# A change to a kernel

A Trainium2 kernel in Tile. Each change is traced through the code before it is run; then its result is given, and at the end why.

## The inputs

From the reference program:

~~~python
D_MODEL = 1024
BATCH = 1
SEQ = 1024
DEPTH = 2
MIX_WIDTH = D_MODEL
ATT_WIDTH = MIX_WIDTH // 2
FOURIER_WIDTH = MIX_WIDTH - ATT_WIDTH
N_HEADS = 8
HEAD_DIM = ATT_WIDTH // (2 * N_HEADS)
V_HEAD_DIM = 2 * HEAD_DIM
N_FGROUPS = 4
FGROUP_DIM = FOURIER_WIDTH // N_FGROUPS
IN_COLS = 3 * ATT_WIDTH + FOURIER_WIDTH
D_FF = ((8 * D_MODEL + 3 * 256 - 1) // (3 * 256)) * 256
Q_BLOCK = 128
LN_EPS = 1e-5
SUBLN_EPS = 1e-5
ALPHA = (2.0 * DEPTH) ** 0.25
BETA = (8.0 * DEPTH) ** -0.25
LAMBDA_STD = 0.1
kernel_name = 'hymba_diffattn_fnet_deepnorm_encoder'
_drawn_inputs = setup_inputs
def setup_inputs(seed: int = 0) -> dict:
    key = jax.random.key(seed)
    ks = jax.random.split(key, 16)
    f32 = jnp.float32
    nrm = lambda k, shape: jax.random.normal(k, shape, f32)
    return {
        'x': nrm(ks[0], (BATCH, SEQ, D_MODEL)),
        'ln_in_g': 1.0 + 0.01 * nrm(ks[1], (D_MODEL,)),
        'ln_in_b': 0.01 * nrm(ks[2], (D_MODEL,)),
        'w_in': nrm(ks[3], (DEPTH, D_MODEL, IN_COLS)) * D_MODEL ** -0.5,
        'lam_params': LAMBDA_STD * nrm(ks[4], (DEPTH, 4, HEAD_DIM)),
        'subln_g': 1.0 + 0.01 * nrm(ks[5], (DEPTH, V_HEAD_DIM)),
        'w_f': nrm(ks[6], (DEPTH, N_FGROUPS, FGROUP_DIM, FGROUP_DIM)) * FGROUP_DIM ** -0.5,
        'b_f': 0.01 * nrm(ks[7], (DEPTH, FOURIER_WIDTH)),
        'w_o': nrm(ks[8], (DEPTH, MIX_WIDTH, D_MODEL)) * (MIX_WIDTH ** -0.5 * BETA),
        'ln1_g': 1.0 + 0.01 * nrm(ks[9], (DEPTH, D_MODEL)),
        'ln1_b': 0.01 * nrm(ks[10], (DEPTH, D_MODEL)),
        'w_gu': nrm(ks[11], (DEPTH, D_MODEL, 2 * D_FF)) * D_MODEL ** -0.5,
        'w_down': nrm(ks[12], (DEPTH, D_FF, D_MODEL)) * (D_FF ** -0.5 * BETA),
        'ln2_g': 1.0 + 0.01 * nrm(ks[13], (DEPTH, D_MODEL)),
        'ln2_b': 0.01 * nrm(ks[14], (DEPTH, D_MODEL)),
    }
def setup_inputs(seed=0):
    import zlib
    import numpy as np
    out = dict(_drawn_inputs(seed))
    spreads = {}
    factors = {'ln_in_g': 4.741,
     'ln_in_b': 2.824,
     'lam_params': 4.736,
     'subln_g': 35.763,
     'b_f': 33.919,
     'ln1_g': 3.685,
     'ln1_b': 3.479,
     'ln2_g': 3.815,
     'ln2_b': 3.603}
    for name, (base, spread) in spreads.items():
        noise = np.random.default_rng([zlib.crc32(name.encode()), seed]).standard_normal(out[name].shape)
        drawn = base * np.exp(spread * noise) if base else spread * noise
        out[name] = __import__('jax').numpy.asarray(drawn.astype(out[name].dtype))
    for name, factor in factors.items():
        out[name] = (out[name] * factor).astype(out[name].dtype)
    return out
~~~

## The kernel

This version passes the check below.

~~~python
import itertools
import math
from contextlib import ExitStack
import numpy as np
import concourse.bass as bass
import concourse.tile as tile
from concourse import mybir
from concourse.masks import make_identity
from concourse._compat import with_exitstack
F32 = mybir.dt.float32
F16 = mybir.dt.float16
F32R = mybir.dt.float32r
AF = mybir.ActivationFunctionType
ALU = mybir.AluOpType
AX = mybir.AxisListType
P = 128
S = 1024
D = 1024
DEPTH = 2
NT = S // P
ND = D // P
ATT = 512
NH = 8
HD = 32
VD = 64
NG = 4
DFF = 2816
NF = DFF // P
QW = 2
TILES = [4, 5, 6, 7, 0, 1, 2, 3]
HOLD = 5
OFF = [(5, 4), (5, 4), (5, 4), (2, 1)]
GROUPS = [1] + [2] * 9 + [3]
LOOK = 4
ALPHA = (2.0 * DEPTH) ** 0.25
EPS = 1e-5
LAM_INIT = [0.8 - 0.6 * math.exp(-0.3 * l) for l in range(DEPTH)]
BIG = 3.0e38
def f32(t):
    return t.bitcast(F32)
@with_exitstack
def encoder(ctx: ExitStack, tc: tile.TileContext, x, ln_in_g, ln_in_b, w_in, lam_params, subln_g,
            w_f, b_f, w_o, ln1_g, ln1_b, w_gu, w_down, ln2_g, ln2_b, dist_c, dft_c, grp_c, qsc_c, out):
    nc = tc.nc
    sb = ctx.enter_context(tc.tile_pool(name="sb", bufs=1))
    ps = ctx.enter_context(tc.tile_pool(name="ps", bufs=1, space=bass.MemoryType.PSUM))
    dr = ctx.enter_context(tc.tile_pool(name="dr", bufs=1, space=bass.MemoryType.DRAM))
    BUFS = {"v": 8, "stk": 4, "stq": 4, "aT": 6, "E": 6, "raw": 4, "w": 2, "st": 2, "su": 2, "on": 3, "dist": 1, "ot": 1}
    cnt = [0]
    def nm(s):
        cnt[0] += 1
        return f"{s}_{cnt[0]}"
    swap = [0]
    def blk(tag, shape=(P, 1024), dt=F32):
        if tag == "s":
            swap[0] ^= 1
            tag = ("su", "st")[swap[0]]
        return sb.tile(list(shape), dt, tag=tag, name=nm(tag), bufs=BUFS[tag])
    def small(shape, tag, bufs, dt=F32):
        return sb.tile(list(shape), dt, tag=tag, name=nm(tag), bufs=bufs)
    alt = [0]
    def bank(tag=None):
        if tag is None:
            alt[0] ^= 1
            tag = ("mm", "tr")[alt[0]]
        return ps.tile([P, 512], F32, tag=tag, name=nm(tag), bufs=2)
    def dbank():
        return ps.tile([P, 1024], F32, tag="S", name=nm("S"), bufs=2)
    def load(o, i):
        nc.sync.dma_start(out=o, in_=i)
    ident = sb.tile([P, P], F32, tag="ident", name="ident")
    make_identity(nc, ident)
    zero = sb.tile([P, 2], F32, tag="zero", name="zero")
    nc.gpsimd.memset(zero, 0.0)
    mhalf = sb.tile([P, 1], F32, tag="mhalf", name="mhalf")
    nc.gpsimd.memset(mhalf, -0.5)
    qsc = sb.tile([P, NH // 2], F32, tag="qsc", name="qsc")
    load(qsc, qsc_c)
    bfT = sb.tile([P, DEPTH, NG], F32, tag="bfT", name="bfT")
    subg = sb.tile([P, DEPTH], F32, tag="subg", name="subg")
    nlam = sb.tile([P, DEPTH], F32, tag="nlam", name="nlam")
    lams = sb.tile([P, DEPTH, 2], F32, tag="lams", name="lams")
    hTh = sb.tile([P, ND, S], F32R, tag="hTh", name="hTh")
    hTl = sb.tile([P, ND, S], F32R, tag="hTl", name="hTl")
    h_dram = dr.tile([NT, P, D], F32, tag="h_dram", name="h_dram")
    u_dram = dr.tile([NG, P, S], F32, tag="u_dram", name="u_dram")
    a_dram = dr.tile([NH, P, ATT], F32, tag="a_dram", name="a_dram")
    def split(hi, lo, src, hi_eng, lo_eng):
        if hi_eng is nc.scalar:
            nc.scalar.copy(hi, src)
        else:
            hi_eng.tensor_copy(out=hi, in_=src)
        lo_eng.tensor_tensor(out=lo, in0=src, in1=f32(hi), op=ALU.subtract)
    def mm3(o, ah, al, bh, bl, start, stop):
        nc.tensor.matmul(o, ah, bh, start=start, stop=False)
        nc.tensor.matmul(o, ah, bl, start=False, stop=False)
        return nc.tensor.matmul(o, al, bh, start=False, stop=stop)
    def load_params():
        lamp = blk("raw", (P, DEPTH, 4 * HD))
        lamm = blk("raw", (P, DEPTH, 2, HD))
        for l in range(DEPTH):
            load(bfT[:, l, :], b_f[l].rearrange("(g p) -> p g", p=P))
            for half in range(2):
                load(subg[half * VD:(half + 1) * VD, l:l + 1], subln_g[l].rearrange("(d o) -> d o", o=1))
            load(lamp[:, l, :], lam_params[l].rearrange("a d -> (a d)").partition_broadcast(P))
        lv = lamp.rearrange("p l (a b d) -> p l a b d", a=2, b=2)
        for l in range(DEPTH):
            nc.vector.tensor_tensor(out=lamm[:, l], in0=lv[:, l, :, 0, :], in1=lv[:, l, :, 1, :], op=ALU.mult)
            nc.vector.tensor_reduce(out=lams[:, l, :], in_=lamm[:, l], op=ALU.add, axis=AX.X)
            nc.scalar.activation(lams[:, l, :], lams[:, l, :], AF.Exp)
            nc.vector.tensor_tensor(out=nlam[:, l:l + 1], in0=lams[:, l, 1:2], in1=lams[:, l, 0:1], op=ALU.subtract)
            nc.vector.tensor_scalar_add(nlam[:, l:l + 1], nlam[:, l:l + 1], -LAM_INIT[l])
            nc.vector.tensor_scalar_mul(subg[:, l:l + 1], subg[:, l:l + 1], 1.0 - LAM_INIT[l])
    def load_dist():
        dist = blk("dist", (P, 2048), F16)
        for c in range(4):
            t = blk("raw", (P, 480))
            load(t, dist_c[:, c * 480:(c + 1) * 480])
            nc.vector.tensor_copy(out=dist[:, c * 480:(c + 1) * 480], in_=t)
        return dist
    def load_ln(g, b):
        t = [blk("E"), blk("E")]
        load(t[0], g.partition_broadcast(P))
        load(t[1], b.partition_broadcast(P))
        return t
    def layer_norm(r, gb, eng=None):
        st = small([P, 2, 6], "bst", 4)
        for k in range(2):
            nc.vector.bn_stats(out=st[:, k, :], in_=r[:, k * 512:(k + 1) * 512])
        mv = small([P, 4], "bmv", 4)
        nc.vector.bn_aggr(out=mv[:, 0:2], in_=st)
        rs, nmr = mv[:, 2:3], mv[:, 3:4]
        nc.vector.tensor_scalar_add(rs, mv[:, 1:2], EPS)
        nc.gpsimd.tensor_tensor(out=rs, in0=rs, in1=mhalf, op=ALU.pow)
        nc.vector.scalar_tensor_tensor(out=nmr, in0=mv[:, 0:1], scalar=-1.0, in1=rs, op0=ALU.mult, op1=ALU.mult)
        nc.scalar.activation(r, r, AF.Identity, bias=nmr, scale=rs)
        nc.vector.tensor_tensor(out=r, in0=r, in1=gb[0], op=ALU.mult)
        (eng or nc.gpsimd).tensor_tensor(out=r, in0=r, in1=gb[1], op=ALU.add)
    def transpose_in(r, i):
        for half in range(2):
            pt = bank("tr").rearrange("p (a b) -> p a b", a=4)
            for j in range(4):
                c = (half * 4 + j) * P
                nc.tensor.transpose(pt[:, j, :], r[:, c:c + P], ident)
            hi = hTh[:, half * 4:half * 4 + 4, i * P:(i + 1) * P]
            lo = hTl[:, half * 4:half * 4 + 4, i * P:(i + 1) * P]
            split(hi, lo, pt, nc.scalar, nc.vector)
    VH = 256
    def load_v(l):
        ts = []
        for k in range(4):
            t = blk("E", (P, 2, 2, VH), F32R)
            raw = blk("raw", (P, 2, VH))
            load(raw, w_in[l, k * 256:(k + 1) * 256, 2 * ATT:2 * ATT + VH].rearrange("(a p) c -> p a c", p=P))
            split(t[:, 0], t[:, 1], raw, nc.scalar, nc.vector if k % 2 else nc.gpsimd)
            ts.append(t)
        return ts
    def proj_v(i, ws):
        o = bank()[:, 0:VH]
        sl = slice(i * P, (i + 1) * P)
        for dt in range(ND):
            w = ws[dt // 2]
            mm3(o, hTh[:, dt, sl], hTl[:, dt, sl], w[:, 0, dt % 2, :], w[:, 1, dt % 2, :], dt == 0, dt == ND - 1)
        t = blk("v", (P, 4, 4, VD), F32R)
        src = o.rearrange("p (a b d) -> p a b d", a=2, b=2)
        split(t[:, 0:2, 0::3, :], t[:, 0:2, 1:3, :], src, nc.scalar, nc.vector)
        return t
    def load_w128(l, c0, tag="w"):
        wh = blk(tag, (P, ND, P), F32R)
        wl = blk(tag, (P, ND, P), F32R)
        for part in range(2):
            raw = blk("raw", (P, 4, P))
            load(raw, w_in[l, part * 512:part * 512 + 512, c0:c0 + P].rearrange("(a p) c -> p a c", p=P))
            split(wh[:, part * 4:part * 4 + 4, :], wl[:, part * 4:part * 4 + 4, :], raw, nc.scalar, nc.gpsimd)
        return wh, wl
    def proj_t(wh, wl, half, o):
        sl = slice(half * 512, half * 512 + 512)
        for dt in range(ND):
            mm3(o, wh[:, dt, :], wl[:, dt, :], hTh[:, dt, sl], hTl[:, dt, sl], dt == 0, dt == ND - 1)
            if dt < ND - 1:
                yield
    def proj_qk(l, pair, stacks):
        srcs = []
        for qk in range(2):
            wh, wl = load_w128(l, qk * ATT + pair * P, "aT" if pair == 0 and qk else "w")
            hi = blk("s", (P, S), F32R)
            lo = blk("s", (P, S), F32R)
            for half in range(2):
                o = bank("mm")
                sl = slice(half * 512, half * 512 + 512)
                yield from proj_t(wh, wl, half, o)
                if qk == 0:
                    sc = qsc[:, pair:pair + 1]
                    nc.scalar.activation(hi[:, sl], o, AF.Copy, scale=sc)
                    nc.vector.scalar_tensor_tensor(out=lo[:, sl], in0=o, scalar=sc, in1=f32(hi[:, sl]),
                                                   op0=ALU.mult, op1=ALU.subtract)
                else:
                    split(hi[:, sl], lo[:, sl], o, nc.scalar, nc.vector)
                if half == 0 or qk == 0:
                    yield
            srcs.append((hi, hi, lo, lo) if qk == 0 else (hi, lo, hi, lo))
        for c in range(4):
            for qk in range(2):
                t = blk(("stk", "stq")[qk], (P, S), F32R)
                for j in range(4):
                    load(f32(t[j * HD:(j + 1) * HD, :]), f32(srcs[qk][j][c * HD:(c + 1) * HD, :]))
                stacks[qk].append(t)
        yield
    def proj_vt(l, pair, vs):
        wh, wl = load_w128(l, 2 * ATT + pair * P)
        for half in range(2):
            o = bank("mm")
            yield from proj_t(wh, wl, half, o)
            t = blk("raw", (P, 512))
            nc.scalar.copy(t, o)
            yield
            pt = bank("mm").rearrange("p (a b d) -> p a b d", a=4, b=2)
            for j in range(4):
                nc.tensor.transpose(pt[:, j], t[:, j * P:(j + 1) * P], ident)
            for j in range(4):
                v = vs[half * 4 + j]
                split(v[:, pair, 0::3, :], v[:, pair, 1:3, :], pt[:, j], nc.scalar, nc.vector)
    def proj_u(l, g):
        wh, wl = load_w128(l, 3 * ATT + g * P)
        for half in range(2):
            o = bank("mm")
            yield from proj_t(wh, wl, half, o)
            t = blk("raw", (P, 512))
            nc.scalar.copy(t, o)
            load(u_dram[g][:, half * 512:half * 512 + 512], t)
            yield
    anchor = [None]
    def step(gen):
        with tc.issue_after(anchor[0].ins):
            next(gen, None)
    def scores(blk_, c):
        h, qt, stacks = blk_["h"], blk_["qt"], blk_["stacks"]
        qs, ks = stacks[0][(h % 2) * 2 + c], stacks[1][(h % 2) * 2 + c]
        s = dbank()
        for half in range(2):
            anchor[0] = nc.tensor.matmul(s[:, half * 512:half * 512 + 512], qs[:, qt * P:qt * P + P],
                                         ks[:, half * 512:half * 512 + 512], start=True, stop=True)
        blk_["s"].append(s)
    def bias_min(blk_, c):
        h, qt, s = blk_["h"], blk_["qt"], blk_["s"][c]
        mn = small([P, 1], "mn", 8)
        e = blk("E")
        nc.vector.tensor_tensor_reduce(
            out=e, in0=s, in1=blk_["dist"][:, 896 - P * qt:896 - P * qt + S], op0=ALU.add, op1=ALU.min,
            scale=2.0 ** -(h + 1), scalar=BIG, accum_out=mn)
        blk_["mn"].append(mn)
        blk_["e"].append(e)
    def expo(blk_, c):
        if c == 0:
            blk_["z"] = small([P, 2], "z", 8)
        e = blk_["e"][c]
        nc.scalar.activation(e, e, AF.Exp, bias=blk_["mn"][c], scale=-1.0, accum_out=blk_["z"][:, c:c + 1])
    def combine(blk_):
        z, es, n = blk_["z"], blk_["e"], blk_["n"]
        rho = small([P, 1], "rho", 6)
        nc.vector.reciprocal(rho, z[:, 1:2])
        nc.vector.scalar_tensor_tensor(out=rho, in0=z[:, 0:1], scalar=nlam[:, blk_["l"]:blk_["l"] + 1], in1=rho,
                                       op0=ALU.mult, op1=ALU.mult)
        z2 = blk_["head"]["z2"][:, blk_["qt"]:blk_["qt"] + 1]
        nc.gpsimd.tensor_tensor(out=z2, in0=z[:, 0:1], in1=z[:, 0:1], op=ALU.mult)
        if n % OFF[n // 16][0] < OFF[n // 16][1]:
            nc.gpsimd.tensor_scalar(out=es[1], in0=es[1], scalar1=rho, scalar2=1.0, op0=ALU.mult, op1=ALU.mult)
            nc.gpsimd.tensor_tensor(out=es[0], in0=es[0], in1=es[1], op=ALU.add)
        else:
            nc.vector.scalar_tensor_tensor(out=es[0], in0=es[1], scalar=rho, in1=es[0], op0=ALU.mult, op1=ALU.add)
    def transpose_a(blk_, kh):
        pt = bank("tr").rearrange("p (a b) -> p a b", a=4)
        for j in range(4):
            c0 = (kh * 4 + j) * P
            anchor[0] = nc.tensor.transpose(pt[:, j, :], blk_["e"][0][:, c0:c0 + P], ident)
        blk_["pt"].append(pt)
    def evac_hi(blk_, kh):
        grp, qq = blk_["grp"], blk_["n"] % QW
        if qq == 0:
            grp["aT"].append([blk("aT", (P, 4, QW * P), F32R) for _ in range(2)])
        nc.scalar.copy(grp["aT"][kh][0][:, :, qq * P:qq * P + P], blk_["pt"][kh])
    def evac_lo(blk_, kh):
        qs = slice((blk_["n"] % QW) * P, (blk_["n"] % QW) * P + P)
        hi, lo = blk_["grp"]["aT"][kh]
        nc.vector.tensor_tensor(out=lo[:, :, qs], in0=blk_["pt"][kh], in1=f32(hi[:, :, qs]), op=ALU.subtract)
    def attn_v(blk_, kh):
        grp, h = blk_["grp"], blk_["h"]
        if kh == 0:
            grp["o"] = bank("mm")
        o = grp["o"][:, :QW * P]
        for kt in range(kh * 4, kh * 4 + 4):
            vt = blk_["vs"][kt].rearrange("p a b d -> p (a b d)")[:, h * P:(h + 1) * P]
            for part in range(2):
                nc.tensor.matmul(o, vt, grp["aT"][kh][part][:, kt % 4, :], start=(kt == 0 and part == 0),
                                 stop=(kt == NT - 1 and part == 1))
    def evac_o(blk_):
        grp = blk_["grp"]
        grp["ot"] = blk_["ot"][:, (blk_["n"] // QW) % 2, :]
        nc.scalar.copy(grp["ot"], grp["o"][:, :QW * P])
    def transpose_o(blk_):
        grp = blk_["grp"]
        grp["po"] = bank("mm").rearrange("p (a b) -> p a b", a=4)
        for qq in range(QW):
            nc.tensor.transpose(grp["po"][:, qq, :], grp["ot"][:, qq * P:qq * P + P], ident)
    def fold_o(blk_):
        pt, hd = blk_["grp"]["po"], blk_["head"]
        if "onat" not in hd:
            full = blk("on", (P, NT + 1, VD))
            hd["full"], hd["onat"] = full, full[:, 1:, :]
            if blk_["h"] == NH - 1:
                nc.gpsimd.memset(full[:, 0, :], 0.0)
        q0 = blk_["qt"] - (QW - 1)
        dst = hd["onat"][:, q0:q0 + QW, :]
        nc.scalar.copy(dst, pt[:, 0:QW, VD:2 * VD])
        nc.vector.tensor_tensor(out=dst, in0=pt[:, 0:QW, 0:VD], in1=dst, op=ALU.add)
    def norm_a(hd, q0, n):
        onat = hd["onat"][:, q0:q0 + n, :]
        sq = blk("on", (P, n, VD))
        nc.gpsimd.tensor_tensor(out=sq, in0=onat, in1=onat, op=ALU.mult)
        rs = small([P, n], "rs", 2)
        nc.vector.tensor_reduce(out=rs, in_=sq, op=ALU.add, axis=AX.X)
        nc.vector.tensor_scalar_mul(rs, rs, 1.0 / VD)
        nc.vector.scalar_tensor_tensor(out=rs, in0=hd["z2"][:, q0:q0 + n], scalar=EPS, in1=rs, op0=ALU.mult,
                                       op1=ALU.add)
        nc.gpsimd.tensor_tensor(out=rs, in0=rs, in1=mhalf.broadcast_to([P, n]), op=ALU.pow)
        nc.vector.tensor_tensor(out=onat, in0=onat, in1=rs.unsqueeze(2).broadcast_to([P, n, VD]), op=ALU.mult)
    def emit_half(l, h, hd, half):
        rows = slice((h % 2) * VD, (h % 2) * VD + VD)
        pt = bank("tr")
        for j in range(4):
            k = half * 4 + j
            if h % 2 == 0:
                nc.tensor.transpose(pt[rows, j * P:(j + 1) * P], hd["onat"][:, k, :], ident)
            else:
                win = hd["full"].rearrange("p k d -> p (k d)")[:, k * VD:(k + 2) * VD]
                nc.tensor.transpose(pt[:, j * P:(j + 1) * P], win, ident)
        g = subg[rows, l:l + 1]
        sl = slice(half * 512, half * 512 + 512)
        nc.scalar.activation(hTh[rows, h // 2, sl], pt[rows, :], AF.Copy, scale=g)
        nc.vector.scalar_tensor_tensor(out=hTl[rows, h // 2, sl], in0=pt[rows, :], scalar=g,
                                       in1=f32(hTh[rows, h // 2, sl]), op0=ALU.mult, op1=ALU.subtract)
    def reload(l, pair):
        g = subg[:, l:l + 1]
        for half in range(2):
            t = blk("raw", (P, 4, P))
            for b in range(2):
                src = a_dram[2 * pair + b].rearrange("p (q d) -> p q d", q=NT)
                load(t[:, :, b * VD:b * VD + VD], src[:, half * 4:half * 4 + 4, :])
            pt = bank("tr")
            for j in range(4):
                nc.tensor.transpose(pt[:, j * P:(j + 1) * P], t[:, j, :], ident)
            sl = slice(half * 512, half * 512 + 512)
            nc.scalar.activation(hTh[:, pair, sl], pt, AF.Copy, scale=g)
            nc.vector.scalar_tensor_tensor(out=hTl[:, pair, sl], in0=pt, scalar=g, in1=f32(hTh[:, pair, sl]),
                                           op0=ALU.mult, op1=ALU.subtract)
    def attention(l, vs, dist, first):
        stacks = [first] + [[[], []] for _ in range(3)]
        heads = [{} for _ in range(NH)]
        blocks = []
        ot = blk("ot", (P, 2, QW * P))
        n = 0
        for h in range(NH):
            for qt in range(NT):
                if qt % QW == 0:
                    grp = {"aT": []}
                blocks.append({"l": l, "h": h, "qt": qt, "n": n, "grp": grp, "vs": vs, "stacks": stacks[h // 2],
                               "head": heads[h], "dist": dist, "ot": ot, "s": [], "mn": [], "e": [], "pt": []})
                n += 1
        plan = [[proj_qk(l, 1, stacks[1]), proj_vt(l, 2, vs), proj_u(l, 0)],
                [proj_qk(l, 2, stacks[2]), proj_vt(l, 3, vs), proj_u(l, 1)],
                [proj_qk(l, 3, stacks[3]), proj_u(l, 2), proj_u(l, 3)],
                [fourier(l)]]
        hs = []
        up = Up(l, hs)
        wo = out_proj(l, hs, up)
        late = []
        gen = iter(())
        NB = len(blocks)
        def at(k, odd=False):
            return [blocks[k]] if 0 <= k < NB and (not odd or k % QW == QW - 1) else []
        for t in range(NB + 8):
            if t % 16 == 0:
                for _ in gen:
                    pass
                if t < NB:
                    gen = itertools.chain(*plan[t // 16])
                if t // 16 == 3:
                    gen = itertools.chain(gen, itertools.takewhile(lambda x: x != "loads", wo))
                if t // 16 == 4:
                    gen = itertools.takewhile(lambda x: x != "late", wo)
            if t < NB and t % NT == 0:
                heads[t // NT]["z2"] = small([P, NT], "z2", 3)
            for b in at(t):
                scores(b, 0)
            for b in at(t - 1):
                expo(b, 1)
            for b in at(t - 3):
                transpose_a(b, 0)
            for b in at(t):
                bias_min(b, 0)
            for b in at(t - 4, True):
                attn_v(b, 0)
            step(gen)
            for b in at(t - 3):
                evac_hi(b, 0)
                evac_lo(b, 0)
            for b in at(t):
                scores(b, 1)
                expo(b, 0)
            for b in at(t - 3):
                transpose_a(b, 1)
            for b in at(t):
                bias_min(b, 1)
            for b in at(t - 4, True):
                attn_v(b, 1)
            step(gen)
            for b in at(t - 5, True):
                transpose_o(b)
            for b in at(t - 3):
                evac_hi(b, 1)
                evac_lo(b, 1)
            for b in at(t - 4, True):
                evac_o(b)
            for b in at(t - 1):
                combine(b)
            step(gen)
            for b in at(t - 6, True):
                fold_o(b)
                h, qt, hd = b["h"], b["qt"], b["head"]
                if h >= NH - 2 and qt % 4 == 3:
                    norm_a(hd, qt - 3, 4)
                    late.append((h, hd, qt // 4))
                if h < NH - 2 and qt == NT - 1:
                    norm_a(hd, 0, NT)
                    load(a_dram[h].rearrange("p (q d) -> p q d", q=NT), hd["onat"])
            step(gen)
        for _ in gen:
            pass
        for h, hd, half in late:
            emit_half(l, h, hd, half)
        for _ in wo:
            pass
        return hs, up
    def fourier(l):
        raw = blk("s")
        load(raw, dft_c[:, 0:1024])
        split(hTh[:, 0, :], hTl[:, 0, :], raw, nc.scalar, nc.vector)
        raw = blk("s", (P, 768))
        load(raw, dft_c[:, 1024:1792])
        split(hTh[:, 1, 0:768], hTl[:, 1, 0:768], raw, nc.scalar, nc.vector)
        tab = [t[:, 0:2, :].rearrange("p a b -> p (a b)") for t in (hTh, hTl)]
        gt = blk("raw", (P, 3, P))
        load(gt, grp_c.rearrange("p (a c) -> p a c", a=3))
        wf = blk("raw", (P, NG, P))
        load(wf, w_f[l].rearrange("g k d -> k g d"))
        for j in range(3):
            o = bank("mm")
            nc.tensor.matmul(o, gt[:, j, :], wf.rearrange("p g d -> p (g d)"), start=True, stop=True)
            cs = slice((j % 2) * 512, (j % 2) * 512 + 512)
            split(hTh[:, 2 + j // 2, cs], hTl[:, 2 + j // 2, cs], o, nc.scalar, nc.vector)
            yield
        add, sub = ALU.add, ALU.subtract
        def tt(o, a, b, op):
            nc.gpsimd.tensor_tensor(out=o, in0=a, in1=b, op=op)
        def one(o, a):
            nc.gpsimd.tensor_copy(out=o, in_=a)
        mids = []
        for g in range(NG):
            u = blk("s")
            load(u, u_dram[g])
            s = blk("s", (P, 2, 512))
            tt(s[:, 0, :], u[:, 0:512], u[:, 512:1024], add)
            tt(s[:, 1, :], u[:, 0:512], u[:, 512:1024], sub)
            f = blk("s")
            up, um = s[:, 0, :], s[:, 1, :]
            tt(f[:, 1:256], um[:, 1:256], um[:, 257:512][:, ::-1], sub)
            one(f[:, 0:1], um[:, 0:1])
            tt(f[:, 256:511], um[:, 1:256], um[:, 257:512][:, ::-1], add)
            one(f[:, 511:512], um[:, 256:257])
            tt(f[:, 768:1024], up[:, 0:256], up[:, 256:512], add)
            v = u[:, 0:256]
            tt(v, up[:, 0:256], up[:, 256:512], sub)
            tt(f[:, 513:640], v[:, 1:128], v[:, 129:256][:, ::-1], sub)
            one(f[:, 512:513], v[:, 0:1])
            tt(f[:, 640:767], v[:, 1:128], v[:, 129:256][:, ::-1], add)
            one(f[:, 767:768], v[:, 128:129])
            lh, ll = blk("w", (P, 8, P), F32R), blk("w", (P, 8, P), F32R)
            for half in range(2):
                pt = bank("mm").rearrange("p (a b) -> p a b", a=4)
                for j in range(4):
                    c = (half * 4 + j) * P
                    nc.tensor.transpose(pt[:, j, :], f[:, c:c + P], ident)
                hs_ = slice(half * 4, half * 4 + 4)
                split(lh[:, hs_, :], ll[:, hs_, :], pt, nc.scalar, nc.vector)
                yield
            def dft(o, terms):
                for n, (k, c0, w) in enumerate(terms):
                    mm3(o, lh[:, k, :], ll[:, k, :], tab[0][:, c0:c0 + w], tab[1][:, c0:c0 + w], n == 0,
                        n == len(terms) - 1)
            fh, fl = blk("s", (P, 2, 512), F32R), blk("s", (P, 2, 512), F32R)
            o = bank("mm")
            dft(o[:, 0:256], [(0, 0, 256), (1, 256, 256)])
            yield
            dft(o[:, 256:512], [(2, 512, 256), (3, 768, 256)])
            yield
            split(fh[:, :, 0:256], fl[:, :, 0:256], o.rearrange("p (a b) -> p a b", a=2), nc.scalar, nc.vector)
            o = bank("mm").rearrange("p (a b c) -> p a b c", a=2, b=2)
            dft(o[:, 0, 0, :], [(4, 1024, 128)])
            dft(o[:, 1, 0, :], [(5, 1152, 128)])
            yield
            dft(o[:, :, 1, :], [(6, 1280, 256), (7, 1536, 256)])
            yield
            split(fh[:, :, 256:512].rearrange("p a (b c) -> p a b c", b=2),
                  fl[:, :, 256:512].rearrange("p a (b c) -> p a b c", b=2), o, nc.scalar, nc.vector)
            mid = small([P, 2, 2], "mid", 4, F32R)
            for part, t in enumerate((fh, fl)):
                nc.vector.tensor_copy(out=mid[:, part, :], in_=f32(t[:, 1, 384:385]).broadcast_to([P, 2]))
                nc.vector.tensor_copy(out=t[:, 1, 384:385], in_=zero[:, 0:1])
            A = [t[:, 2, g * P:(g + 1) * P] for t in (hTh, hTl)]
            nB = [t[:, 2, 512 + g * P:512 + (g + 1) * P] for t in (hTh, hTl)]
            Bp = [t[:, 3, g * P:(g + 1) * P] for t in (hTh, hTl)]
            mh, ml = hTh[:, 4 + g, :], hTl[:, 4 + g, :]
            bias = bfT[:, l, g:g + 1]
            def evac(view, src, psum=False, mh=mh, ml=ml, bias=bias):
                dh, dl = view(mh), view(ml)
                if psum:
                    nc.scalar.activation(dh, src, AF.Identity, bias=bias)
                    nc.vector.scalar_tensor_tensor(out=dl, in0=src, scalar=bias, in1=f32(dh), op0=ALU.add,
                                                   op1=ALU.subtract)
                else:
                    split(dh, dl, src, nc.scalar, nc.gpsimd)
            def q4(t, a, n, r):
                return t.rearrange("p (k r) -> p r k", r=4)[:, r, a:a + n]
            for rev in range(2):
                B = Bp if rev else nB
                ob = bank("mm")
                mm3(ob, A[0], A[1], fh[:, 0, :], fl[:, 0, :], True, False)
                yield
                mm3(ob, B[0], B[1], fh[:, 1, :], fl[:, 1, :], False, True)
                o = blk("raw", (P, 512))
                nc.scalar.activation(o, ob, AF.Identity, bias=bias)
                if not rev:
                    evac(lambda t: t[:, 0:512].rearrange("p (k e) -> p k e", e=2)[:, :, 1], o[:, 0:256])
                    evac(lambda t: q4(t, 0, 128, 2), o[:, 256:384])
                    evac(lambda t: q4(t, 0, 128, 0), o[:, 384:512])
                else:
                    evac(lambda t: t[:, 512:1024].rearrange("p (k e) -> p k e", e=2)[:, :, 1][:, ::-1], o[:, 0:256])
                    evac(lambda t: q4(t, 128, 128, 2)[:, ::-1], o[:, 256:384])
                    evac(lambda t: q4(t, 129, 127, 0)[:, ::-1], o[:, 385:512])
                yield
            mids.append((mid, A, evac))
        o = bank("mm")
        for g, (mid, A, evac) in enumerate(mids):
            mm3(o[:, 2 * g:2 * g + 2], A[0], A[1], mid[:, 0, :], mid[:, 1, :], True, True)
        for g, (mid, A, evac) in enumerate(mids):
            evac(lambda t: t[:, 512:513], o[:, 2 * g:2 * g + 1], True)
        yield
    def reloads(l):
        for pair in range(3):
            reload(l, pair)
            yield
    def out_proj(l, hs, up):
        ws = []
        order = [4, 5, 6, 7, 0, 1, 2, 3]
        gb = None
        for n, e in enumerate(order):
            if n == 5:
                yield "loads"
                gb = load_ln(ln1_g[l], ln1_b[l])
            tag = ("stk", "stk", "w", "s", "s", "stq", "stq", "aT")[n]
            wh, wl = blk(tag, (P, 1024), F32R), blk(tag, (P, 1024), F32R)
            for part in range(2):
                raw = blk("raw", (P, 512))
                cs = slice(part * 512, part * 512 + 512)
                load(raw, w_o[l, e * P:(e + 1) * P, cs])
                split(wh[:, cs], wl[:, cs], raw, nc.scalar, nc.gpsimd)
            ws.append((wh, wl))
        def part(i, o, ns):
            sl = slice(i * P, (i + 1) * P)
            for n in ns:
                e = order[n]
                for half in range(2):
                    cs = slice(half * 512, half * 512 + 512)
                    mm3(o[:, cs], hTh[:, e, sl], hTl[:, e, sl], ws[n][0][:, cs], ws[n][1][:, cs], n == 0, n == ND - 1)
                yield
        def close(i, o):
            r = blk("v")
            load(r, h_dram[i])
            nc.vector.scalar_tensor_tensor(out=r, in0=r, scalar=ALPHA, in1=o, op0=ALU.mult, op1=ALU.add)
            layer_norm(r, gb, nc.vector if i >= NT - 2 else None)
            hs.append(r)
            if i == 3:
                up.prepare()
            if i >= 2:
                up.operands(i - 2)
        os = [dbank(), dbank()]
        for i in range(2):
            yield from part(i, os[i], range(NG))
        yield from reloads(l)
        for i in range(2):
            yield from part(i, os[i], range(NG, ND - 1))
        yield "late"
        for i in range(2):
            for _ in part(i, os[i], [ND - 1]):
                pass
            close(i, os[i])
        for i in range(2, NT):
            o = dbank()
            for _ in part(i, o, range(ND)):
                pass
            close(i, o)
        up.operands(NT - 2)
        up.begin()
        for m in ORDER[:2]:
            up.product(0, m, None)
        for i in range(4, NT):
            if i == NT - 1:
                up.operands(i)
            up.sums(i, ((7, T1, T1),))
    H = 512
    T0, T1 = slice(0, H), slice(H, 2 * H)
    K0, K1 = slice(0, 4), slice(4, 8)
    ORDER = [2, 4, 5, 3, 6, 1, 7]
    LEFT = {1: ("00", "11", ALU.add), 2: ("01", "11", ALU.add), 3: ("00", None, None), 4: ("11", None, None),
            5: ("00", "10", ALU.add), 6: ("01", "00", ALU.subtract), 7: ("10", "11", ALU.subtract)}
    SUMS = {1: [("g0", 1), ("u1", 1)], 2: [("u0", 1), ("u1", -1)], 3: [("g1", 1), ("u1", 1)],
            4: [("g0", 1), ("u0", 1)], 5: [("g0", -1), ("g1", 1)], 6: [("u1", 1)], 7: [("g0", 1)]}
    class Up:
        def __init__(self, l, hs):
            self.l, self.hs = l, hs
            self.raw, self.left, self.open = {}, {}, set()
        def operand(self, src, hi, lo):
            pt = bank().rearrange("p (a b) -> p a b", a=4)
            for j in range(4):
                nc.tensor.transpose(pt[:, j, :], src[:, j * P:(j + 1) * P], ident)
            split(hi, lo, pt, nc.scalar, nc.vector)
        def prepare(self):
            t = blk("dist", (P, 2, H))
            self.temp, self.wraw = t[:, 0].rearrange("p (a b) -> p a b", a=4), [t[:, 1], blk("ot", (P, H))]
            self.load(0)
            for m in ORDER[:2]:
                self.produce(0, m, "aT")
            names = [(6, "E"), (6, "E"), (1, "aT"), (1, "aT"), (7, "E"), (7, "aT")]
            self.cross = {1: [], 6: [], 7: []}
            for m, tag in names:
                self.cross[m].append([blk(tag, (P, 2, H), F32R) for _ in range(2)])
        def begin(self):
            t = blk("su"), blk("su")
            self.sum = {"g0": t[0][:, T0], "u0": t[0][:, T1], "g1": t[1][:, T0], "u1": t[1][:, T1]}
        def right(self, m, kt):
            if m in self.cross:
                t = self.cross[m][kt // 2]
                return t[0][:, kt % 2, :], t[1][:, kt % 2, :]
            k, c = {2: (kt, T0), 4: (4 + kt, T0), 5: (4 + kt, T1), 3: (kt, T1)}[m]
            return hTh[:, k, c], hTl[:, k, c]
        def operands(self, i):
            r, sl = self.hs[i], slice(i * P, (i + 1) * P)
            first, second = (T0, T1) if i < 4 else (T1, T0)
            kf, ks = (K0, K1) if i < 4 else (K1, K0)
            self.operand(r[:, first], hTh[:, kf, sl], hTl[:, kf, sl])
            t = blk("raw", (P, H))
            nc.gpsimd.tensor_tensor(out=t, in0=r[:, second], in1=r[:, first], op=ALU.subtract)
            self.operand(t, hTh[:, ks, sl], hTl[:, ks, sl])
            if i < 4:
                return
            self.sums(i, ((6, T0, T0), (1, T0, T1)))
        def sums(self, i, what):
            r, q, cs = self.hs[i], self.hs[i - 4], slice((i - 4) * P, (i - 3) * P)
            for m, a, b in what:
                t = blk("raw" if m != 1 else "on", (P, H))
                (nc.vector if m == 1 else nc.gpsimd).tensor_tensor(out=t, in0=q[:, a], in1=r[:, b], op=ALU.add)
                pt = bank().rearrange("p (a b) -> p a b", a=4)
                for j in range(4):
                    nc.tensor.transpose(pt[:, j, :], t[:, j * P:(j + 1) * P], ident)
                for k in range(2):
                    hi, lo = self.cross[m][k]
                    split(hi[:, :, cs], lo[:, :, cs], pt[:, 2 * k:2 * k + 2, :], nc.scalar, nc.vector)
        def load(self, j):
            for name, tag in (("01", "on"), ("11", "raw"), ("00", "raw"), ("10", "on")):
                k, c = int(name[0]), int(name[1])
                t = blk(tag, (P, 4, P))
                c0 = c * DFF + j * P
                load(t, w_gu[self.l, k * H:k * H + H, c0:c0 + P].rearrange("(a p) c -> p a c", p=P))
                self.raw[j, name] = t
        def produce(self, j, m, tag="stk"):
            a, b, op = LEFT[m]
            t = blk(tag, (P, 2, 4, P), F32R)
            src = self.raw[j, a]
            if b is not None:
                if m in (2, 5):
                    src = self.temp
                nc.gpsimd.tensor_tensor(out=src, in0=self.raw[j, a], in1=self.raw[j, b], op=op)
            split(t[:, 0], t[:, 1], src, nc.scalar, nc.gpsimd)
            self.left[j, m] = t
        def product(self, j, m, acts):
            o = bank()
            t = self.left.pop((j, m))
            for kt in range(4):
                bh, bl = self.right(m, kt)
                anchor[0] = mm3(o, t[:, 0, kt, :], t[:, 1, kt, :], bh, bl, kt == 0, kt == 3)
            for name, sign in SUMS[m]:
                dst = self.sum[name]
                if name not in self.open:
                    self.open.add(name)
                    nc.scalar.activation(dst, o, AF.Copy, scale=float(sign))
                else:
                    nc.vector.tensor_tensor(out=dst, in0=dst, in1=o, op=ALU.add if sign > 0 else ALU.subtract)
            if m == 3:
                nc.scalar.activation(self.sum["g1"], self.sum["g1"], AF.Silu)
            if m == 7:
                nc.scalar.activation(self.sum["g0"], self.sum["g0"], AF.Silu)
                self.open = set()
            if m == 1:
                tag = ("stq", "stq", "st")[j % 3]
                acts[j] = blk(tag, (P, S), F32R), blk(tag, (P, S), F32R)
            if m in (1, 7):
                c, x = (T1, "1") if m == 1 else (T0, "0")
                g, u = self.sum["g" + x], self.sum["u" + x]
                nc.vector.tensor_tensor(out=u, in0=u, in1=g, op=ALU.mult)
                split(acts[j][0][:, c], acts[j][1][:, c], u, nc.scalar, nc.vector)
    def ffn(l, hs, up, finish, ahead):
        def load_down(group):
            wd = {}
            for half in range(2):
                for j in group:
                    t = blk("stk" if len(group) == 3 and (half or j == group[2]) else "w", (P, 2, H), F32R)
                    raw = up.wraw[len(wd) % 2]
                    load(raw, w_down[l, j * P:(j + 1) * P, half * H:half * H + H])
                    split(t[:, 0], t[:, 1], raw, nc.scalar, nc.vector)
                    wd[j, half] = t
            return wd
        def down(group, wd, first, order):
            for u, (i, half) in enumerate(order):
                sl = slice(i * P, (i + 1) * P)
                cs = slice(half * H, half * H + H)
                if u % 2 == 0:
                    pair = dbank()
                o = pair[:, (u % 2) * H:(u % 2) * H + H]
                for n, j in enumerate(group):
                    w = wd[j, half]
                    mm3(o, acts[j][0][:, sl], acts[j][1][:, sl], w[:, 0], w[:, 1], n == 0, n == len(group) - 1)
                if first:
                    nc.vector.scalar_tensor_tensor(out=hs[i][:, cs], in0=hs[i][:, cs], scalar=ALPHA, in1=o,
                                                   op0=ALU.mult, op1=ALU.add)
                else:
                    nc.vector.tensor_tensor(out=hs[i][:, cs], in0=o, in1=hs[i][:, cs], op=ALU.add)
                yield i, half
        seq = [(j, m) for j in range(NF) for m in ORDER]
        made = 2
        done, j, acts = [], 0, {}
        for n, size in enumerate(GROUPS):
            group = []
            if n > 0:
                units = down(done, wd, n == 1, [(i, half) for half in range(2) for i in range(NT)])
            ks = range(2, 7), range(8, 12)
            for k in range(size * len(ORDER)):
                jj, m = seq[(j * len(ORDER)) + k]
                pos = j * len(ORDER) + k
                if m == ORDER[2] and jj + 1 < NF:
                    up.load(jj + 1)
                while made < len(seq) and made < pos + LOOK:
                    up.produce(*seq[made])
                    made += 1
                if pos > 1:
                    up.product(jj, m, acts)
                if m == ORDER[-1]:
                    group.append(jj)
                for kk in ks:
                    if n > 0 and k in kk:
                        c = kk.index(k)
                        for _ in range((c + 1) * NT // len(kk) - c * NT // len(kk)):
                            step(units)
            wd = load_down(range(j, j + size))
            j += size
            done = group
        gb, extra = ahead()
        for i, half in down(done, wd, False, [(i, half) for i in TILES for half in range(2)]):
            if half:
                finish(i, hs[i], gb)
        return extra
    gb = load_ln(ln_in_g, ln_in_b)
    def enter(i, r):
        load(h_dram[i], r)
        transpose_in(r, i)
    for i in range(NT):
        r = blk("v")
        load(r, x[i * P:(i + 1) * P, :])
        layer_norm(r, gb)
        enter(i, r)
    load_params()
    dist = load_dist()
    wv = load_v(0)
    for l in range(DEPTH):
        order = TILES if l else list(range(NT))
        vs = {i: proj_v(i, wv) for i in order[:HOLD]}
        stacks = [[], []]
        for _ in proj_qk(l, 0, stacks):
            pass
        vs.update({i: proj_v(i, wv) for i in order[HOLD:]})
        hs, up = attention(l, vs, dist, stacks)
        def finish(i, r, gb, l=l, hs=hs):
            layer_norm(r, gb, nc.vector if i in (2, 3) else None)
            if l == DEPTH - 1:
                load(out[i * P:(i + 1) * P, :], r)
                return
            load(h_dram[i], r)
            n = TILES.index(i)
            for k in TILES[n - 2:n - 1] if n < NT - 1 else TILES[n - 2:]:
                transpose_in(hs[k], k)
        def ahead(l=l):
            gb = load_ln(ln2_g[l], ln2_b[l])
            return gb, (load_v(l + 1), load_dist()) if l + 1 < DEPTH else (None, None)
        wv, dist = ffn(l, hs, up, finish, ahead)
def _tables():
    p = np.arange(P)[:, None]
    xx = np.arange(1920)[None, :]
    dist = np.abs(p - (xx - 896)).astype(np.float32)
    def cs(fn, ns, ss):
        a = (np.asarray(ns, np.int64)[:, None] * np.asarray(ss, np.int64)[None, :]) % S
        return fn(2.0 * np.pi * a / S)
    def tiles(t):
        return [t[i:i + P] for i in range(0, len(t), P)]
    r2, r4 = np.arange(256), np.arange(P)
    ee = np.concatenate([cs(np.cos, r2, 4 * r4), cs(np.sin, r2, 4 * r4)], axis=1)
    ee[:, P] = np.where(r2 % 2, -1.0, 1.0)
    dft = np.concatenate(
        tiles(cs(np.cos, r2, 2 * r2 + 1)) + tiles(cs(np.sin, r2 + 1, 2 * r2 + 1))
        + [cs(np.cos, r4, 4 * r4 + 2), cs(np.sin, r4 + 1, 4 * r4 + 2)] + tiles(ee), axis=1).astype(np.float32)
    c = np.arange(P, dtype=np.int64)
    a = 2.0 * np.pi * ((c[:, None] * c[None, :]) % P) / P
    sc = 1.0 / math.sqrt(P * S)
    grp = np.concatenate([np.cos(a) * sc, -np.sin(a) * sc, np.sin(a) * sc], axis=1).astype(np.float32)
    head = np.arange(P)[:, None] // VD + 2 * np.arange(NH // 2)[None, :]
    qsc = (-(HD ** -0.5) * 2.0 ** (head + 1)).astype(np.float32)
    return {"dist_c": dist, "dft_c": dft, "grp_c": grp, "qsc_c": qsc}
_INS = ["x", "ln_in_g", "ln_in_b", "w_in", "lam_params", "subln_g", "w_f", "b_f", "w_o", "ln1_g", "ln1_b",
        "w_gu", "w_down", "ln2_g", "ln2_b"]
def kernel(**inputs):
    import concourse.bacc as bacc
    from concourse.bass_utils import run_bass_kernel_spmd
    nc = bacc.Bacc("TRN2", target_bir_lowering=False, num_devices=1, dynamic_dma_scratch_size=1024)
    arrays, args = {}, []
    for name in _INS:
        a = np.ascontiguousarray(inputs[name])
        if name == "x":
            a = a.reshape(S, D)
        arrays[f"in_{name}"] = a
        args.append(nc.dram_tensor(f"in_{name}", a.shape, mybir.dt.from_np(a.dtype), kind="ExternalInput").ap())
    for name, a in _tables().items():
        arrays[f"in_{name}"] = a
        args.append(nc.dram_tensor(f"in_{name}", a.shape, mybir.dt.from_np(a.dtype), kind="ExternalInput").ap())
    args.append(nc.dram_tensor("out_0", (S, D), F32, kind="ExternalOutput").ap())
    with tile.TileContext(nc, schedule_with_timeline_sim=True) as tc:
        encoder(tc, *args)
    r = run_bass_kernel_spmd(nc, [arrays], core_ids=[0])
    return np.ascontiguousarray(r.results[0]["out_0"]).reshape(1, S, D)
~~~

## The check

Each version is built for the chip and then run in the instruction-level simulator with its race detector on. The run must end, and the outputs must be finite and agree with the reference within bounds. A version can fail by a data race, a semaphore race, a deadlock, NaN or inf, wrong values, a read of memory that it has not written, or a refusal by the build. The simulator fills memory that was never written with NaN and refuses most reads of bytes that still belong to an earlier tile. Tile gives a tile its slot at its first write; tiles of one tag take their slots in the order in which the code first writes them, while other ready work may be reordered; a deadlock over slots is found when the kernel is built.

## Change 1, to the kernel above

~~~diff
--- before.py
+++ after.py
@@ -31,6 +31,18 @@
 HOLD = 5
 OFF = [(5, 4), (5, 4), (5, 4), (2, 1)]
 GROUPS = [1] + [2] * 9 + [3]
+FIRST, LAST = GROUPS[0], NF - GROUPS[-1]
+UNITS1 = [0, 0, 1, 2, 1, 2, 2, 0, 2, 2, 2, 2, 0, 0]
+UNITS = [2] * 14
+EA, EB = False, False
+PLAN = {("2", 0): ["L1"], ("2", 1): ["R1"], ("2", 2): ["S1v"], ("2", 3): ["T1v"],
+        ("1", 0): ["S3v", "S2v", "T2v"], ("1", 1): ["L6", "R6"],
+        ("6", 0): ["T3v", "L7"], ("6", 1): ["R7"], ("6", 2): ["T4v"],
+        ("7", 0): ["L4"], ("7", 1): ["R4"],
+        ("4", 0): ["L5"], ("4", 1): ["R5"], ("4", 2): ["S4v"],
+        ("5", 0): ["L3"], ("5", 1): ["R3"],
+        ("3", 0): ["L2"], ("3", 1): ["R2"]}
+AHEAD = {("2", i) for i in range(4)}
 LOOK = 4
 ALPHA = (2.0 * DEPTH) ** 0.25
 EPS = 1e-5
@@ -91,10 +103,10 @@
         else:
             hi_eng.tensor_copy(out=hi, in_=src)
         lo_eng.tensor_tensor(out=lo, in0=src, in1=f32(hi), op=ALU.subtract)
-    def mm3(o, ah, al, bh, bl, start, stop):
-        nc.tensor.matmul(o, ah, bh, start=start, stop=False)
-        nc.tensor.matmul(o, ah, bl, start=False, stop=False)
-        return nc.tensor.matmul(o, al, bh, start=False, stop=stop)
+    def mm3(o, ah, al, bh, bl, start, stop, more=False):
+        nc.tensor.matmul(o, ah, bh, start=start, stop=False, skip_group_check=more)
+        nc.tensor.matmul(o, ah, bl, start=False, stop=False, skip_group_check=more)
+        return nc.tensor.matmul(o, al, bh, start=False, stop=stop, skip_group_check=more)
     def load_params():
         lamp = blk("raw", (P, DEPTH, 4 * HD))
         lamm = blk("raw", (P, DEPTH, 2, HD))
@@ -710,14 +722,101 @@
             if m == 7:
                 nc.scalar.activation(self.sum["g0"], self.sum["g0"], AF.Silu)
                 self.open = set()
+            if m not in (1, 7):
+                return
+            c, x = (T1, "1") if m == 1 else (T0, "0")
+            g, u = self.sum["g" + x], self.sum["u" + x]
+            if FIRST <= j < LAST:
+                nc.vector.tensor_tensor(out=self.place(j, x), in0=u, in1=g, op=ALU.mult)
+                return
             if m == 1:
-                tag = ("stq", "stq", "st")[j % 3]
+                tag = "stq" if LAST <= j < NF - 1 else "st"
                 acts[j] = blk(tag, (P, S), F32R), blk(tag, (P, S), F32R)
-            if m in (1, 7):
-                c, x = (T1, "1") if m == 1 else (T0, "0")
-                g, u = self.sum["g" + x], self.sum["u" + x]
-                nc.vector.tensor_tensor(out=u, in0=u, in1=g, op=ALU.mult)
-                split(acts[j][0][:, c], acts[j][1][:, c], u, nc.scalar, nc.vector)
+            nc.vector.tensor_tensor(out=u, in0=u, in1=g, op=ALU.mult)
+            split(acts[j][0][:, c], acts[j][1][:, c], u, nc.scalar, nc.vector)
+        def raws(self):
+            q = [blk("stq") for _ in range(4)]
+            self.A = {"21": q[0][:, T0], "22": q[1][:, T0], "S": q[2][:, T0], "11": q[3][:, T0], "12": q[3][:, T1]}
+            self.B = {"12": q[0][:, T1], "T": q[1][:, T1], "11": q[2][:, T1], "21": self.wraw[0], "22": self.wraw[1]}
+        def slot(self, n, name):
+            if n % 2 and name in ("11", "22"):
+                name = "22" if name == "11" else "11"
+            return self.A[name]
+        def place(self, j, x):
+            n, c = (j - FIRST) // 2, (j - FIRST) % 2
+            return self.slot(n, str(int(x) + 1) + str(c + 1))
+    CHAIN = [("1", "11"), ("6", "12"), ("7", "22"), ("4", "21"), ("5", "22"), ("3", "12"), ("2", "11")]
+    def down7(l, hs, up, pairs):
+        B = up.B
+        def fetch(n, name):
+            if n < len(pairs):
+                j, c = pairs[n] + int(name[0]) - 1, int(name[1]) - 1
+                load(B[name], w_down[l, j * P:(j + 1) * P, c * H:c * H + H])
+        def comb(o, a, b, op, eng=None):
+            (eng or nc.gpsimd).tensor_tensor(out=o, in0=a, in1=b, op=op)
+        add, sub = ALU.add, ALU.subtract
+        operands = {}
+        LEFT7 = {"1": "11", "6": "11", "7": "21", "4": "22", "5": "S", "3": "11", "2": "12"}
+        RIGHT7 = {"1": "11", "6": "T", "7": "12", "4": "T", "5": "11", "3": "22", "2": "21"}
+        DONE7 = {"7": "12", "5": "11", "3": "22", "2": "21"}
+        def left(n, p):
+            t = blk("st", (P, 2, H), F32R)
+            split(t[:, 0], t[:, 1], up.slot(n, LEFT7[p]), nc.scalar, nc.vector if EA else nc.gpsimd)
+            operands[n, p, 0] = t
+        def right(n, p):
+            t = blk("w", (P, 2, H), F32R)
+            split(t[:, 0], t[:, 1], B[RIGHT7[p]], nc.scalar, nc.vector if EB else nc.gpsimd)
+            operands[n, p, 1] = t
+            if p in DONE7:
+                fetch(n + 1, DONE7[p])
+        def sums(n, what):
+            A = {k: up.slot(n, k) for k in up.A}
+            for name, eng in what:
+                if name == "S1":
+                    comb(A["S"], A["21"], A["22"], add, eng)
+                if name == "S2":
+                    comb(A["11"], A["S"], A["11"], sub, eng)
+                if name == "S3":
+                    comb(A["21"], A["11"], A["21"], sub, eng)
+                if name == "S4":
+                    comb(A["11"], A["12"], A["11"], sub, eng)
+                if name == "T1":
+                    comb(B["11"], B["12"], B["11"], sub, eng)
+                if name == "T2":
+                    comb(B["T"], B["22"], B["11"], sub, eng)
+                if name == "T3":
+                    comb(B["12"], B["22"], B["12"], sub, eng)
+                if name == "T4":
+                    comb(B["T"], B["21"], B["T"], sub, eng)
+        seq = [(n, p, c) for n in range(len(pairs)) for p, c in CHAIN]
+        NEXT = {a[0]: b[0] for a, b in zip(CHAIN, CHAIN[1:] + CHAIN[:1])}
+        def act(n, p, i):
+            for op in PLAN.get((p, i), ()):
+                m = n + 1 if (p, i) in AHEAD else n
+                if m >= len(pairs):
+                    continue
+                if op[0] == "L":
+                    left(m, op[1])
+                elif op[0] == "R":
+                    right(m, op[1])
+                else:
+                    sums(m, ((op[:2], nc.vector if op[2:] == "v" else nc.gpsimd),))
+        for i in range(4):
+            act(-1, "2", i)
+        for t, (n, p, c) in enumerate(seq):
+            for i in range(4):
+                if p in "152" and i % 2 == 0:
+                    if i == 0:
+                        os = []
+                    os.append(dbank())
+                at, bt = operands[n, p, 0], operands[n, p, 1]
+                o = os[i // 2][:, (i % 2) * H:(i % 2) * H + H]
+                sl = slice(i * P, (i + 1) * P)
+                mm3(o, at[:, 0, sl], at[:, 1, sl], bt[:, 0], bt[:, 1], p in "152", True, p not in "152")
+                dst = hs[i + (4 if c[0] == "2" else 0)][:, T0 if c[1] == "1" else T1]
+                nc.vector.tensor_tensor(out=dst, in0=o, in1=dst, op=ALU.add)
+                act(n, p, i)
+                yield
     def ffn(l, hs, up, finish, ahead):
         def load_down(group):
             wd = {}
@@ -747,12 +846,13 @@
                 yield i, half
         seq = [(j, m) for j in range(NF) for m in ORDER]
         made = 2
-        done, j, acts = [], 0, {}
+        j, acts = 0, {}
+        up.raws()
         for n, size in enumerate(GROUPS):
-            group = []
-            if n > 0:
-                units = down(done, wd, n == 1, [(i, half) for half in range(2) for i in range(NT)])
-            ks = range(2, 7), range(8, 12)
+            if n == 1:
+                units = down([0], wd, True, [(i, half) for half in range(2) for i in range(NT)])
+            elif n == 2:
+                units = down7(l, hs, up, list(range(FIRST, LAST, 2)))
             for k in range(size * len(ORDER)):
                 jj, m = seq[(j * len(ORDER)) + k]
                 pos = j * len(ORDER) + k
@@ -763,16 +863,16 @@
                     made += 1
                 if pos > 1:
                     up.product(jj, m, acts)
-                if m == ORDER[-1]:
-                    group.append(jj)
-                for kk in ks:
-                    if n > 0 and k in kk:
-                        c = kk.index(k)
-                        for _ in range((c + 1) * NT // len(kk) - c * NT // len(kk)):
-                            step(units)
-            wd = load_down(range(j, j + size))
+                for _ in range(0 if n == 0 else UNITS1[k] if n == 1 else UNITS[k] if k < len(UNITS) else 0):
+                    step(units)
+            if n == 0:
+                wd = load_down([0])
+                for name in ("11", "12", "21", "22"):
+                    load(up.B[name], w_down[l, (FIRST + int(name[0]) - 1) * P:(FIRST + int(name[0])) * P,
+                                            (int(name[1]) - 1) * H:int(name[1]) * H])
             j += size
-            done = group
+        done = list(range(LAST, NF))
+        wd = load_down(done)
         gb, extra = ahead()
         for i, half in down(done, wd, False, [(i, half) for i in TILES for half in range(2)]):
             if half:
~~~

### Trace

1. The hunks in order.
 - Constants: `FIRST, LAST` = 1, 19; `UNITS1`, `UNITS`, `PLAN` and `AHEAD` drive the interleaving.
 - `mm3`: gains `more`, passed as `skip_group_check`.
 - `Up.product`: for j = 1..18 the gated product goes to `place(j, x)`; acts for j = 0 and 21 use tag `st`, 19 and 20 use `stq`.
 - `raws`: four `stq` tiles (4 KiB each) plus `wraw` hold the A and B blocks.
 - `down7`: a seven-product scheme using tags `st`, `w` and PSUM `S`.
 - `ffn`: group 1 runs `down([0])`, groups 2 to 10 run `down7`; `load_down` is called only for j = 0 and for 19 to 21.

2. Is the algebra right? A's row is the sequence half (`str(int(x) + 1)`) and its column the j inside the pair; B's row is that j and its column the output half.
 - The sums are S1=A21+A22, S3=A11-A21, S2=S1-A11, S4=A12-S2, T1=B12-B11, T2=B22-T1, T3=B22-B12 and T4=B21-T2.
 - The first chain is P1 into 11, P1+P6 into 12, P1+P6+P7 into 22, and plus P4 into 21. With P4=A22(B21-T2), the last is C21.
 - The second chain is P5 into 22 and P5+P3 into 12; P2 alone goes into 11.
 - Totals: C11=P1+P2, C12=P1+P6+P5+P3, C22=P1+P6+P7+P5. These are Winograd's formulas with the correct signs.

3. Do in-place sums destroy a value still needed?
 - `("1", 0): ["S3v", "S2v", "T2v"]` takes S3 from the original A11 before S2 overwrites it. L1 copied A11 earlier, at `("2", 0)`.
 - R1 at `("2", 1)` copies B11 before T1 replaces it at `("2", 3)`.
 - T3 overwrites B12 at `("6", 0)`, after T1. R7 follows at `("6", 1)`.
 - R6 reads T at `("1", 1)`, before T4 at `("6", 2)`; R4 follows at `("7", 1)`.
 - S4 overwrites S2 at `("4", 2)`, after L6; L3 follows at `("5", 0)`.
 - Every operand is split from the right version.

4. Do the refills of B come too early? `DONE7` refills 12 after R7 (unit 5), 11 after R5 (unit 13), 22 after R3 (unit 17) and 21 after R2 (unit 21). The sums T1 and T2 ran before units 13 and 17, and T4 before unit 21. The next pair first reads B11 at R1, unit 25. The initial loads are issued at the end of group 0. There `load_down([0])` fills `wraw[0]` and `wraw[1]` and splits them, then `load(up.B[name], ...)` overwrites them. Tile tracks that write-after-read dependency.

5. Does the next pair overwrite A too early? In a group, product k precedes that trip's two units, so before product k units 0 to 2k-1 are done.
 - First j: k=5 writes 21. The old 21 was last read by L7 at unit 4; units 0 to 9 are done.
 - k=6 writes "11", which for odd n is physical 22. The old 22 was last read by L4 at unit 8; units 0 to 11 are done.
 - k=12 writes "22", physical 11 for odd n. The old reader L3 is unit 16; units 0 to 23 are done.
 - k=13 writes 12. The old readers are S4 (unit 14) and L2 (unit 20); units 0 to 25 are done.
 - Ahead work: L1 at unit 24 (trip k=12) reads "11" from k=6. S1 at unit 26 follows product 13, so it sees 21 and 22. S itself was last read by L5 at unit 12.
 - For an odd current pair the two physical names exchange, with the same timing. The swap in `slot` closes this.

6. Do the counts end exactly? `UNITS1` sums to 0+0+1+2+1+2+2+0+2+2+2+2+0+0=16, the number of `down([0])` units. These multiply `hs` by ALPHA once, before any `down7` addition. There are nine pairs (1, 3, ..., 17) of 28 units, 252 in all. Groups 2 to 9 give 8×28=224, and the first 14 trips of group 10 give 28, so 252. Each unit's work precedes its `yield`, so the last one runs too.

7. Can `stq` starve? Four bufs are held by q[0..3].
 - In group 10, `acts[19]` is first written at k=5, after units 0 to 9. q[0] ended with R7 (unit 5); q[1] ended with L4 (unit 8) and R4 (unit 9). So two slots are free in program order, with no margin.
 - `acts[20]` comes at k=12. q[2] ended with R5 (unit 13) and q[3] with L2 (unit 20), both within units 0 to 23.
 - No fetch revives a q tile, since `if n < len(pairs)` stops it.
 - Earlier, out_proj's `stq` weights are finished before the first q write. No cycle appears.

8. Can `st` or `w` starve? `acts[0]` takes both `st` slots and is read by group 1's units, all done by k=11. L1 of pair 0 is first written in group 2. In steady state L6 arrives at unit 1 beside L1, L7 at unit 4 after L1's last matmul at unit 3, and L4 at unit 8 after L6; never three are live. `w` follows the same spacing, with `wd`'s two tiles gone before R1. `acts[21]` at k=19 follows unit 27. The last `load_down(done)` needs two `w` and four `stk`, after all right operands and products are over.

9. PSUM: is accumulation across evacuations safe? `os` holds two `S` tiles, four 2 KiB banks, one per i. Each i starts with `p in "152"`, and later products of the chain add without start into the same bank. The Trainium skill's PSUM page says VectorE accesses leave the written bits alone, that a synchronised partial read is allowed, and that start clears only its own bank. No other start hits those banks before the chain ends: p=5 and p=2 allocate new tiles, two bufs turning over only after the previous i pair's last add. Bank-level dependencies order the add against the next matmul. The builder's body for `skip_group_check` is left out; each preceding matmul had stop set, and the flag is passed on the continuing ones.

10. Operand legality. `comb` runs on VectorE over SBUF (every sum in `PLAN` ends in v). `split` with GpSimd takes SBUF sources only. `dst` addition has one PSUM input. `at[:, 0, sl]` is 128×128 with sl inside 512, and `bt[:, 0]` is 128×512, one bank. All start at partition 0. Tag sizes are unchanged at 4 KiB, so space does not grow.

11. Rounding and the second layer. Sums are fp32 and each product keeps the three-term split, so the extra cancellation is of fp32 size. `ahead` still runs after `load_down(done)`, so the `dist` slot holding `wraw[0]` is reused only after its reads. `hs` is indexed by natural row i, which fits `hs[i + 4]`.

12. Weighing. No fault was found. The riskiest access is the first write of `acts[19]` into q[0] and q[1]'s slots at k=5, closed by `("7", 1): ["R4"]` at unit 9 under `UNITS = [2] * 14`. The remaining doubt lies in the group-check flag and in slot scheduling. The forecast is a pass.

Verdict before the run: it passes the check (chance of passing: 87 in 100).

### Result

The version passed the check.

## Why change 1 passed

A near version read memory that it had not written, or went out of bounds:

~~~text
RuntimeError: Attempt to read data for sbuf tensor stq_1318_6352 (id: 881) accessed memory that's potentially conflicting with
  - stq_1170_5305 (line 70, id: 791)
~~~

From that version to this one:

~~~diff
--- before.py
+++ after.py
@@ -35,10 +35,10 @@
 UNITS1 = [0, 0, 1, 2, 1, 2, 2, 0, 2, 2, 2, 2, 0, 0]
 UNITS = [2] * 14
-EA, EB = True, True
+EA, EB = False, False
 PLAN = {("2", 0): ["L1"], ("2", 1): ["R1"], ("2", 2): ["S1v"], ("2", 3): ["T1v"],
         ("1", 0): ["S3v", "S2v", "T2v"], ("1", 1): ["L6", "R6"],
-        ("6", 0): ["T3", "L7"], ("6", 1): ["R7"], ("6", 2): ["T4"],
+        ("6", 0): ["T3v", "L7"], ("6", 1): ["R7"], ("6", 2): ["T4v"],
         ("7", 0): ["L4"], ("7", 1): ["R4"],
-        ("4", 0): ["L5"], ("4", 1): ["R5"], ("4", 2): ["S4"],
+        ("4", 0): ["L5"], ("4", 1): ["R5"], ("4", 2): ["S4v"],
         ("5", 0): ["L3"], ("5", 1): ["R3"],
         ("3", 0): ["L2"], ("3", 1): ["R2"]}
@@ -773,15 +773,15 @@
             A = {k: up.slot(n, k) for k in up.A}
             for name, eng in what:
-                if name == "S1v":
+                if name == "S1":
                     comb(A["S"], A["21"], A["22"], add, eng)
-                if name == "S2v":
+                if name == "S2":
                     comb(A["11"], A["S"], A["11"], sub, eng)
-                if name == "S3v":
+                if name == "S3":
                     comb(A["21"], A["11"], A["21"], sub, eng)
                 if name == "S4":
                     comb(A["11"], A["12"], A["11"], sub, eng)
-                if name == "T1v":
+                if name == "T1":
                     comb(B["11"], B["12"], B["11"], sub, eng)
-                if name == "T2v":
+                if name == "T2":
                     comb(B["T"], B["22"], B["11"], sub, eng)
                 if name == "T3":
~~~

The near version broke in the dispatch of the in-place sums. `PLAN` writes an engine mark into the name ("S1v"). `act` strips it: `sums(m, ((op[:2], nc.vector if op[2:] == "v" else nc.gpsimd),))`. `sums` must therefore compare with two characters, and `if name == "S1":` does, as do S2, S3, T1 and T2.

The near version compared with "S1v", "S2v", "S3v", "T1v" and "T2v". None can equal `op[:2]`, so those five sums never ran and nothing raised. `A["S"]`, which is `q[2][:, T0]`, and `B["T"]`, which is `q[1][:, T1]`, then had no writer before `right(0, "6")` and `left(0, "5")` read them. Both lie in tiles of tag `stq`, whose slots had held earlier `stq` tiles. The message names two `stq` tiles: a read in one of bytes still belonging to the other. Likely the first such read is R6 of T at `("1", 1)`; the message names neither the instruction nor the half. The rule is the check's own: most reads of bytes that still belong to an earlier tile are refused.

The other edits (`EA, EB`, and the "v" on T3, T4 and S4) only choose the engine. With the names matching, S1 is written at `("2", 2)` and T2 at `("1", 0)`, before any read.

The trace in hindsight. The forecast was right. Steps 2, 3, 5, 6 and 7 decide it: the sums, their order, the A overwrites, the unit counts and the `stq` turnover all recount correctly, including 16 units for `UNITS1`, 252 for `down7`, and units 0 to 9 done before `acts[19]`.



The gap is in steps 2, 3 and 10: they take each `PLAN` entry as an executed sum without matching `op[:2]` against the names in `sums`, and the near version broke exactly there. Step 12 named the `acts[19]` slots as riskiest instead of the first writes of S and T.

Step 9 rested on the unseen body behind `skip_group_check`; the pass settles that the build and simulator accept it, along with the slot doubt. It settles nothing about the chip, which was not run.

To carry over. When a table of string codes drives which operations run, match each code, after any slicing, against the names its handler compares with; an unmatched name silently drops its operation, which can be the only write of a buffer that later code reads.
